# A change to a kernel

A Trainium2 kernel in raw Bass. Each change is traced through the code before it is run; then its result is given, and at the end why.

## The inputs

From the reference program:

~~~python
D_MODEL = 1024
BATCH = 1
SEQ = 1024
DEPTH = 2
DEC_BATCH = 1
DEC_SEQ = 32
PAST_LEN = 256
CHUNK = 64
N_AB_LAYERS = (DEPTH + 1) // 2
N_C_LAYERS = DEPTH // 2
A_WIDTH = D_MODEL // 2
B_WIDTH = D_MODEL // 2
B_GROUPS = 8
B_HEAD_DIM = B_WIDTH // B_GROUPS
GMLP_CHUNK = 128
CONV_A_WIDTH = 31
C_WIDTH = D_MODEL
CONV_C_WIDTH = 3
D_FF = 2816
CONV_F_WIDTH = 3
EPS = 1e-6
kernel_name = "hybrid_streaming_conv_gmlp_encoder_step"
_drawn_inputs = setup_inputs
def setup_inputs(seed: int = 0) -> dict:
    key = jax.random.key(seed)
    ks = jax.random.split(key, 24)
    nrm = jax.random.normal
    f32 = jnp.float32
    d = D_MODEL
    return {
        "x_prompt": nrm(ks[0], (BATCH, SEQ, d), f32),
        "x_sample": nrm(ks[1], (DEC_BATCH, DEC_SEQ, d), f32),
        "state_conv_a": 0.5 * nrm(ks[2], (N_AB_LAYERS, DEC_BATCH, CONV_A_WIDTH - 1, A_WIDTH), f32),
        "state_conv_c": nrm(ks[3], (N_C_LAYERS, DEC_BATCH, CONV_C_WIDTH - 1, C_WIDTH), f32),
        "state_ffn": nrm(ks[4], (DEPTH, DEC_BATCH, CONV_F_WIDTH - 1, D_FF), f32),
        "norm_mix": 1.0 + 0.05 * nrm(ks[5], (DEPTH, d), f32),
        "norm_ffn": 1.0 + 0.05 * nrm(ks[6], (DEPTH, d), f32),
        "norm_final": 1.0 + 0.05 * nrm(ks[7], (d,), f32),
        "w_in_ab": nrm(ks[8], (N_AB_LAYERS, d, 2 * A_WIDTH + 2 * B_WIDTH), f32) * d ** -0.5,
        "conv_a_w": nrm(ks[9], (N_AB_LAYERS, CONV_A_WIDTH, A_WIDTH), f32) * CONV_A_WIDTH ** -0.5,
        "conv_a_b": 0.02 * nrm(ks[10], (N_AB_LAYERS, A_WIDTH), f32),
        "ln_a_g": 1.0 + 0.05 * nrm(ks[11], (N_AB_LAYERS, A_WIDTH), f32),
        "ln_a_b": 0.02 * nrm(ks[12], (N_AB_LAYERS, A_WIDTH), f32),
        "ln_v_g": 1.0 + 0.05 * nrm(ks[13], (N_AB_LAYERS, B_WIDTH), f32),
        "ln_v_b": 0.02 * nrm(ks[14], (N_AB_LAYERS, B_WIDTH), f32),
        "ws_b": nrm(ks[15], (N_AB_LAYERS, B_GROUPS, GMLP_CHUNK, GMLP_CHUNK), f32) * GMLP_CHUNK ** -0.5,
        "bs_b": 1.0 + 0.05 * nrm(ks[16], (N_AB_LAYERS, B_GROUPS, GMLP_CHUNK), f32),
        "w_out_ab": nrm(ks[17], (N_AB_LAYERS, A_WIDTH + B_WIDTH, d), f32) * (A_WIDTH + B_WIDTH) ** -0.5,
        "w_in_c": nrm(ks[18], (N_C_LAYERS, d, 3 * C_WIDTH), f32) * d ** -0.5,
        "conv_c_w": nrm(ks[19], (N_C_LAYERS, CONV_C_WIDTH, C_WIDTH), f32) * CONV_C_WIDTH ** -0.5,
        "w_out_c": nrm(ks[20], (N_C_LAYERS, C_WIDTH, d), f32) * C_WIDTH ** -0.5,
        "w_up": nrm(ks[21], (DEPTH, d, 2 * D_FF), f32) * d ** -0.5,
        "conv_f_w": nrm(ks[22], (DEPTH, CONV_F_WIDTH, D_FF), f32) * CONV_F_WIDTH ** -0.5,
        "w_down": nrm(ks[23], (DEPTH, D_FF, d), f32) * D_FF ** -0.5,
    }
def setup_inputs(seed=0):
    import zlib
    import numpy as np
    out = dict(_drawn_inputs(seed))
    spreads = {}
    factors = {'conv_a_b': 2.819, 'ln_a_b': 5.895, 'ln_v_b': 3.01}
    for name, (base, spread) in spreads.items():
        noise = np.random.default_rng([zlib.crc32(name.encode()), seed]).standard_normal(out[name].shape)
        drawn = base * np.exp(spread * noise) if base else spread * noise
        out[name] = __import__('jax').numpy.asarray(drawn.astype(out[name].dtype))
    for name, factor in factors.items():
        out[name] = (out[name] * factor).astype(out[name].dtype)
    return out
~~~

## The kernel

This version passes the check below. Parts that the changes do not touch are left out, as marked.

~~~python
import numpy as np
import concourse.bass as bass
from concourse import mybir
from contextlib import ExitStack
F32 = mybir.dt.float32
F32R = mybir.dt.float32r
ALU = mybir.AluOpType
ACT = mybir.ActivationFunctionType
P = 128
D = 1024
SEQ = 1024
DEC = 32
DFF = 2816
AW = 512
TAPS_A = 31
EPS = 1e-6
KD = D // P
SAMPLE = SEQ
COLS = SEQ + DEC
# ... lines 20 to 22 left out
GAP = 2
GAP_COLS = COLS + GAP
ROW_TILES = 9
FF_TILES = DFF // P
FF_BLOCKS = FF_TILES // 2
# ... lines 28 to 44 left out
AB_SLABS = 24
# ... lines 46 to 51 left out
AB_JOBS = 40
# ... lines 53 to 60 left out
C_JOBS = C_UPS + 24
KP = KD // 2
HALF = COLS // 2
PART = HALF // 2
HALF_PROMPT = SEQ - HALF
X_B11, X_T1, X_B21, X_B22, X_T2, X_T3, X_T4 = (HALF * i for i in range(7))
X_B12 = X_T1
KP_COLS = 7 * HALF
GROUPS = 7
# ... lines 70 to 72 left out
UNITS = []
# ... lines 74 to 77 left out
FF_DONE = 2 * FF_BLOCKS * GROUPS + 8 * FF_BLOCKS
FF_EVAC = 2 * FF_BLOCKS * 4 + 8 * FF_BLOCKS
FIRST = ("pair", 0, 0)
# ... lines 81 to 86 left out
DONE0 = _starts(AB_JOBS, FF_DONE, C_JOBS)
# ... lines 88 to 98 left out
def group_done(p, b, q, i):
    return _unit_at(p, DONE0, GROUPS, 8, ("pair", b, q)) + i + 1
# ... lines 101 to 107 stand in the diff
    return _unit_at(p, EVAC0, 4, 8, ("pair", b, q)) + which
def down_read(p, b, m):
    return _unit_at(p, EVAC0, 4, 8, ("down", b)) + m + 1
def step_of(p, unit, i=0):
    return _unit_at(p, STEP0, GROUPS, 2, unit) + i - (0 if unit == FIRST else GROUPS - FIRST_ENTRIES)
def pos_of(p, unit, i=0):
    at = _unit_at(p, POS0, GROUPS, 4, unit) + (i if unit[0] == "pair" else 2 * i)
    return at - (0 if unit == FIRST else GROUPS - FIRST_POS)
def slab_of(p, unit, i=0):
    return _unit_at(p, SLAB0, 2, 2, unit) + i
def _tables():
    released, last_step = [], []
    after = []
# ... lines 121 to 132 left out
        for unit in UNITS:
# ... lines 134 to 146 left out
    at, after = DONE0[2], []
# ... lines 148 to 159 left out
LOADED = [16 * (1 + sum(raw_slot(i) == raw_slot(n) for i in range(n))) for n in range(N_SLABS)]
def evacuated(job):
    return job + 1 if job < JOB_V[0] else job - 7
def c_done(job):
# ... lines 164 to 173 stand in the diff
    with ExitStack() as ctx:
        place_at = [1152]
        def place(name, cols, dt=F32):
# ... lines 177 to 182 left out
        def sem(name):
            return ctx.enter_context(nc.semaphore(name))
        x, _ = place("x", KD * COLS)
        xs_hi, xs_hi_at = place("xs_hi", KP * KP_COLS, F32R)
        xs_lo, xs_lo_at = place("xs_lo", KP * KP_COLS, F32R)
# ... lines 188 to 193 left out
        r_rows, _ = place("r_rows", COLS)
        sumsq = r_rows
# ... lines 196 to 230 left out
        psum = ctx.enter_context(nc.psum_tensor("psum", [P, 8, 512], F32))
        def cst(name, at, n=1):
            at += OFF[name]
            return const[:, at:at + n] if at < AB_CONST else ab_const[:, at - AB_CONST:at - AB_CONST + n]
        x_t = x[:].rearrange("p (m n) -> p m n", m=KD)
# ... lines 236 to 245 left out
        GW = GAP_COLS + 2
        conv_in = [work[:, 0:GW], tail_hi[:, 0:GW]]
        conv_out = [work[:, GW:GW + GAP_COLS], tail_hi[:, GW:GW + GAP_COLS]]
        at = GW + GAP_COLS
        prod = [work[:, at:at + COLS], work[:, at + COLS:at + 2 * COLS]]
        factor = conv_in[0][:, 2:2 + COLS]
        c_factor = [prod[1], tail_hi[:, 2 * GW:2 * GW + COLS]]
        c_prod = [prod[0], tail_lo[:, 0:COLS]]
        slots_hi = overlay("slots_hi", act_hi_at, 0, 2 * COLS)
        slots_lo = overlay("slots_lo", act_lo_at, 0, 2 * COLS)
# ... lines 256 to 267 stand in the diff
        tmp = [work[:, i * COLS:(i + 1) * COLS] for i in range(2)]
        tap_prod = [raw[:, 2 * SLAB:2 * SLAB + AO_COLS], work[:, 2 * COLS:2 * COLS + AO_COLS]]
# ... lines 270 to 274 left out
        at = ROW_TILES * AW
# ... lines 276 to 284 left out
        def half(ap, i):
            return ap[:, i * HALF:(i + 1) * HALF]
        def xs(buf, kp, which, cols=HALF):
            at = kp * KP_COLS + which
            return buf[:, at:at + cols]
        def normed_tile(buf, m):
            return xs(buf, m // 2, X_B21 if m % 2 else X_B11, COLS)
        def ring(p, unit, i=0):
# ... lines 293 to 328 left out
        tile_done = sem("tile_done")
        tile_evacuated = sem("tile_evacuated")
        xg_hi_ready = sem("xg_hi_ready")
        xg_ready = sem("xg_ready")
        square_ready = sem("square_ready")
        squares_summed = sem("squares_summed")
# ... lines 335 to 337 left out
        r_spread = sem("r_spread")
# ... lines 339 to 355 left out
        early_sum = sem("early_sum")
# ... lines 357 to 377 left out
        silu_done = sem("silu_done")
# ... lines 379 to 384 stand in the diff
        t1_ready = sem("t1_ready")
        t2_ready = sem("t2_ready")
        t3_ready = sem("t3_ready")
        t4_ready = sem("t4_ready")
        part_copied = sem("part_copied")
# ... lines 390 to 392 left out
        stored = sem("stored")
        block = ctx.enter_context(nc.Block())
        @block.sync
        def _(sp):
            def load_slab(n):
                sp.dma_start(raw_at(n), slabs[n:n + 1, :, :].rearrange("s p n -> p (s n)")).then_inc(
                    raw_loaded[raw_slot(n)], 16)
            def load_slabs(first, end):
                for n in range(first, end):
                    before = n - 2 if n < AB_SLABS else n - 4
                    sp.wait_ge(weights_ready, LAST_STEP[before] + 1)
                    load_slab(n)
            def load_x(m):
                sp.dma_start(x_t[:, m, :], x_in[m * P:(m + 1) * P, :]).then_inc(x_loaded[m], 16)
            load_slab(0)
            gains = slice(OFF["gain"], OFF["gain"] + 5 * KD)
            sp.dma_start(const[:, gains], consts_in[:, gains]).then_inc(gains_loaded, 16)
# ... lines 410 to 413 left out
            sp.dma_start(ab_const, consts_in[:, AB_CONST:N_CONST]).then_inc(ab_const_loaded, 16)
            load_slabs(2, 4)
# ... lines 416 to 422 stand in the diff
            load_slabs(4, 14)
            sp.wait_ge(v_sample_ready, 2)
            sp.dma_start(v_out, lnv_g).then_inc(v_stored, 16)
            load_slabs(14, 18)
            sp.wait_ge(tile_evacuated, evacuated(JOB_S[3]))
            sp.wait_ge(v_stored, 16)
            sp.wait_ge(a_conv_done, 6)
# ... lines 430 to 462 left out
        def _(pe):
# ... lines 464 to 519 left out
            def phase_start(p):
                slab = SLAB0[p]
                early, late = (4, 6) if p == 0 else (0, 5)
                up_job(p, 0, slab, 0, fresh=True)
# ... lines 524 to 530 stand in the diff
                up_part(1, ring1, range(late, KD)).then_inc(tile_done, 1)
            def turn_v(c):
# ... lines 533 to 646 left out
            def first_pair(p):
                s = p // 2
                n = 2 * FF_BLOCKS * s
                def weights(i):
                    pe.wait_ge(weights_ready, step_of(p, FIRST, i) + 1)
# ... lines 652 to 655 left out
                def gate_tile(kps, first_bank, x_even, x_odd):
                    for kp in kps:
# ... lines 658 to 660 left out
                        last = block_product(a12, x_odd, first_bank, kp, False, kp == KP - 1)
                    last.then_inc(tile_done, 1)
                gate_tile(range(KP - 1), x_bank, X_B11, X_B21)
                pe.wait_ge(tile_evacuated, EVAC0[p])
# ... lines 665 to 671 stand in the diff
                    last = block_product(a21, X_B11, Z_BANK, kp, kp == 0, False)
                last.then_inc(tile_done, 1)
                pe.wait_ge(part_copied, 3 * n + 1)
                for kp in range(KP):
                    last = block_product(a21, X_B12, x_bank, kp, kp == 0, False)
                last.then_inc(tile_done, 1)
                a22 = weights(3)
                for kp in range(KP):
                    block_product(a22, X_B21, Z_BANK, kp, False, kp == KP - 1)
                rms_spread(p, psum[:, Y_BANK, 300:300 + ROW_REST])
                for kp in range(KP):
                    last = block_product(a22, X_B22, x_bank, kp, False, kp == KP - 1)
                last.then_inc(tile_done, 1)
            def pair(p, b, q):
# ... lines 686 to 690 left out
                def weights(i):
                    pe.wait_ge(weights_ready, step_of(p, unit, i) + 1)
                    return ring(p, unit, i)
                def combined(ready):
                    if second:
                        pe.wait_ge(ready, KP * (s + 1))
# ... lines 697 to 774 left out
            for m in range(KD):
# ... lines 776 to 787 left out
                    last = down_tile(m % 2, slab, m % 2 * 4 + k, k, k, 4)
# ... lines 789 to 795 stand in the diff
                                            one[:], start=True, stop=True)
# ... lines 797 to 830 left out
        def _(pool):
# ... lines 832 to 838 left out
            def split_lo(step, slab, src):
                pool.wait_ge(weights_hi, step + 1)
                nc.gpsimd.tensor_tensor(w_lo[:, slab], src, w_hi[:, slab].bitcast(F32),
                                        ALU.subtract).then_inc(weights_ready, 1)
            def split_lo_halves(step, slab, src):
# ... lines 844 to 846 left out
                nc.gpsimd.tensor_tensor(w_lo[:, b], src[:, ENTRY:SLAB], w_hi[:, b].bitcast(F32),
                                        ALU.subtract).then_inc(weights_ready, 1)
            def lo(p, n):
                split_lo(LAST_STEP[n], plain_ring(p, n), raw_at(n))
            def entry_lo(p, b, q, *entries):
                for i in entries:
                    split_lo(step_of(p, ("pair", b, q), i), ring(p, ("pair", b, q), i), entry(p, b, q, i))
# ... lines 854 to 860 stand in the diff
                pool.wait_ge(mean_sq_ready, p + 1)
                nc.gpsimd.tensor_tensor(r_col[:, 0:ROW_TILES], mean_sq[:, 0:ROW_TILES], minus_half[:, 0:ROW_TILES],
                                        ALU.pow).then_inc(r_col_ready, 1)
            def pool_taps(c, first, end):
                for i in range(first, end):
# ... lines 866 to 875 left out
                    nc.gpsimd.tensor_tensor(pool_sum[c % 2], a, tap_prod[(POOL_TAPS * c + i) % 2],
                                            ALU.add).then_inc(a_pool_sum, 1)
            def row_rstd(n):
# ... lines 879 to 905 stand in the diff
                    else:
                        for i in range(2):
                            split_lo_halves(step_of(p, unit, i), ring(p, unit, i), raw_at(slab_of(p, unit, i)))
            lo(0, 0)
            lo(0, 1)
# ... lines 911 to 930 left out
            n0 = SLAB0[2]
# ... lines 932 to 963 left out
        def _(act):
# ... lines 965 to 976 left out
            def entry_hi(p, b, q, *entries):
                unit = ("pair", b, q)
                sums = 4 * ((2 * FF_BLOCKS - 1) * (p // 2) + 2 * b + q - 1)
                for i in entries:
                    act.wait_ge(tile_done, RELEASED[pos_of(p, unit, i) - RING])
                    if i in (0, 5) or unit == FIRST:
                        n = slab_of(p, unit, 1 if i == 0 or i == 1 else 0)
                        act.wait_ge(raw_loaded[raw_slot(n)], LOADED[n])
                    elif i > 1:
                        act.wait_ge(sums_ready, sums + (3, 2, 1, 0, 4)[i - 2])
                    nc.scalar.activation(w_hi[:, ring(p, unit, i)], entry(p, b, q, i),
                                         ACT.Copy).then_inc(weights_hi, 1)
            def hi(n):
                split_hi(0, n)
            def xg_high(p, m):
                nc.scalar.activation(hi_t[:, m, :], x_t[:, m, :], ACT.Identity,
                                     scale=cst("gain", p * KD + m)).then_inc(xg_hi_ready, 1)
# ... lines 994 to 997 left out
            def tap_products(c, first, end):
                for i in range(first, end):
# ... lines 1000 to 1007 left out
                    nc.scalar.activation(tap_prod[(POOL_TAPS * c + i) % 2], a_in[c][:, k:k + AO_COLS], ACT.Identity,
                                         scale=cst("conv_a_w", c * TAPS_A + k)).then_inc(a_tap_product, 1)
# ... lines 1010 to 1063 left out
            def v_norm():
                act.wait_ge(neg_mean_ready, 1)
                for t in reversed(range(ROW_TILES)):
                    n = P if t < 8 else DEC
                    nc.scalar.activation(v_rows[0:n, t, :], v_rows[0:n, t, :], ACT.Identity,
                                         scale=rstd[0:n, t:t + 1],
# ... lines 1070 to 1104 left out
            def a_silu(c):
                act.wait_ge(a_normed, c + 1)
                nc.scalar.activation(a_out[c], a_out[c], ACT.Silu, scale=cst("ln_a_g", c),
                                     bias=cst("ln_a_b", c)).then_inc(a_silu_done, 1)
            a_silu(0)
            a_silu(1)
            for c in range(4):
# ... lines 1112 to 1119 left out
                nc.scalar.activation(ah[c][:, SAMPLE:SAMPLE + DEC], a_out[c][:, AO_SAMPLE:AO_SAMPLE + DEC],
                                     ACT.Copy).then_inc(act_hi_ready, 1)
            def last_down(p, n0, read):
                for m in range(KD):
                    if m in (0, 2, 4):
                        split_hi(p - 1, n0 + 1 + m // 2)
# ... lines 1126 to 1159 stand in the diff
                nc.scalar.activation(g[:, at + PART:2 + SEQ], psum[:, Y_BANK + 1, 0:split],
# ... lines 1161 to 1177 stand in the diff
                    nc.scalar.activation(xs(xs_hi, kp, X_T1), t1[kp], ACT.Copy).then_inc(t1_hi, 1)
            def hidden_hi(p, b, q):
                a = ACT0[p] + 2 * b + q
                act.wait_ge(product_done, a - ACT0[1] + 1)
                if b == FF_BLOCKS - 1:
                    act.wait_ge(tile_done, group_done(p, b, 1, GROUPS - 1))
                elif b >= 1:
                    act.wait_ge(tile_done, down_done(p, b - 1, KD - 1))
                slot = q + (2 if b == FF_BLOCKS - 1 else 0)
                nc.scalar.activation(ah[slot], prod[q], ACT.Copy).then_inc(act_hi_ready, 1)
            def silu_gate(p, b, q):
                l = p // 2
# ... lines 1190 to 1197 stand in the diff
            def pair(p, at):
                unit, before, after = UNITS[at], UNITS[at - 1], UNITS[at + 1]
# ... lines 1200 to 1204 left out
                if before == FIRST:
                    entry_hi(p, b, q, 2)
                    t1_high(p)
                    entry_hi(p, b, q, 3)
                else:
                    entry_hi(p, b, q, *((2, 3) if before[0] == "down" else (3,)))
                act.wait_ge(tile_done, group_done(p, b, q, 0))
# ... lines 1212 to 1219 stand in the diff
                if q == 0 and b >= 2:
                    hidden_hi(p, b - 1, 1)
                if before[0] == "pair":
                    silu_gate(p, before[1], before[2])
                entry_hi(p, b, q, 5)
                act.wait_ge(tile_done, group_done(p, b, q, 2))
# ... lines 1226 to 1232 stand in the diff
                    hidden_hi(p, 0, 1)
                if after[0] == "pair":
                    entry_hi(p, after[1], after[2], 0, 1, 2)
                else:
                    down_hi(p, after[1], 0)
            def down(p, at):
                unit, before = UNITS[at], UNITS[at - 1]
# ... lines 1240 to 1246 left out
                after = UNITS[at + 1]
# ... lines 1248 to 1259 left out
            n0 = SLAB0[2]
# ... lines 1261 to 1281 left out
            for c in range(3):
                cols = chunk(c)
                for m in range(KD):
                    act.wait_ge(tile_evacuated, FINAL_EVAC + KD * c + m + 1)
                    nc.scalar.activation(end_square[m][:, cols], x_t[:, m, cols],
                                         ACT.Square).then_inc(square_ready, 1)
                    if m >= DVE_Y:
                        act.wait_ge(square_ready, KD * (4 + c) + m + 1)
                        nc.scalar.activation(x_t[:, m, cols], x_t[:, m, cols], ACT.Identity,
                                             scale=cst("gain", 4 * KD + m)).then_inc(x_scaled, 1)
        @block.vector
        def _(dve):
# ... lines 1294 to 1299 left out
            def times_r(done, pset, out):
                dve.wait_ge(tile_done, done)
                dve.tensor_tensor(wide(out), wide_banks(pset), wide(r_rows), ALU.mult)
# ... lines 1303 to 1319 stand in the diff
                dve.scalar_tensor_tensor(lo_t[:, m, :], x_t[:, m, :], cst("gain", p * KD + m),
                                         hi_t[:, m, :].bitcast(F32), ALU.mult,
                                         ALU.subtract).then_inc(xg_ready, 1)
            def add_down(done, before, pset, m, loaded=None):
# ... lines 1324 to 1326 left out
                dve.wait_ge(tile_evacuated, before)
                dve.tensor_tensor(wide(x_t[:, m, :]), wide_banks(pset), wide(x_t[:, m, :]), ALU.add)
                dve.tensor_tensor(x_t[:, m, chunk(2)], rest_bank(pset), x_t[:, m, chunk(2)],
                                  ALU.add).then_inc(tile_evacuated, 1)
# ... lines 1331 to 1359 left out
            def conv_more(t, par, w_at, w_name, k):
                dve.wait_ge(conv_tap, t * 3 + k)
                dve.scalar_tensor_tensor(conv_out[par], conv_in[par][:, k:k + GAP_COLS], cst(w_name, w_at + k),
                                         conv_out[par], ALU.mult, ALU.add).then_inc(conv_tap, 1)
            def low(out, src, high):
                return dve.tensor_tensor(out, src, high.bitcast(F32), ALU.subtract)
# ... lines 1366 to 1368 left out
            for m in range(KD):
# ... lines 1370 to 1376 stand in the diff
            rms(0)
            def ab_times_r(job, out):
                times_r(job + 1, job % 2, out)
            def tap(c, k):
                if k < DVE_TAPS:
                    w = cst("conv_a_w", c * TAPS_A + k)
                    src = a_in[c][:, k:k + SEQ]
                if k == 0:
# ... lines 1385 to 1388 left out
                    dve.tensor_scalar(conv_acc, src, w, b, ALU.mult, ALU.add).then_inc(a_tap, 1)
                elif k < DVE_TAPS:
                    dve.wait_ge(a_tap, DVE_TAPS * c + k)
                    dve.scalar_tensor_tensor(conv_acc, src, w, conv_acc, ALU.mult, ALU.add).then_inc(a_tap, 1)
                else:
# ... lines 1394 to 1399 left out
                    part = pool_sum[c % 2]
# ... lines 1401 to 1548 left out
            def sums(p, b, q, which, s1_free=None):
                unit = ("pair", b, q)
                u, g = slab_of(p, unit, 0), slab_of(p, unit, 1)
                n = 4 * ((2 * FF_BLOCKS - 1) * (p // 2) + 2 * b + q - 1)
                a11, a12, a21, a22 = raw_half(g, 0), raw_half(g, 1), raw_half(u, 0), raw_half(u, 1)
                if which == 1:
                    dve.wait_ge(raw_loaded[raw_slot(u)], LOADED[u])
                    dve.wait_ge(raw_loaded[raw_slot(g)], LOADED[g])
                    if s1_free is not None:
                        dve.wait_ge(weights_ready, s1_free + 1)
                    dve.tensor_tensor(s1, a21, a22, ALU.add).then_inc(sums_ready, 1)
                    dve.tensor_tensor(a21, a21, a11, ALU.subtract).then_inc(sums_ready, 1)
                elif which == 2:
                    dve.wait_ge(weights_ready, step_of(p, unit, 0) + 1)
                    dve.wait_ge(sums_ready, n + 2)
                    dve.tensor_tensor(a11, s1, a11, ALU.subtract).then_inc(sums_ready, 1)
                else:
                    dve.wait_ge(weights_ready, step_of(p, unit, 1) + 1)
                    dve.wait_ge(sums_ready, n + 3)
                    dve.tensor_tensor(a12, a12, a11, ALU.subtract).then_inc(sums_ready, 1)
            def normed_low(p, m):
                dve.wait_ge(xg_hi_ready, KD * p + m + 1)
                dve.scalar_tensor_tensor(normed_tile(xs_lo, m), x_t[:, m, :], cst("gain", p * KD + m),
                                         normed_tile(xs_hi, m).bitcast(F32), ALU.mult,
                                         ALU.subtract).then_inc(xg_ready, 1)
            def last_down(p, add):
                for m in range(KD):
# ... lines 1576 to 1602 stand in the diff
                    low(xs(xs_lo, kp, X_T1), t1[kp], xs(xs_hi, kp, X_T1)).then_inc(t1_ready, 1)
            def clear_history(*buffers):
                for g in buffers:
                    dve.memset(g[:, 0:2], 0.0)
            def hidden_lo(p, b, q):
# ... lines 1608 to 1610 left out
                low(al[slot], prod[q], ah[slot]).then_inc(act_ready, 1)
            def pair_number(p, b, q):
                return 2 * FF_BLOCKS * (p // 2) + 2 * b + q
# ... lines 1614 to 1642 stand in the diff
                conv_tap_k(p, 0, 0, 2)
            def gate_second_half(p, b, q):
# ... lines 1645 to 1647 left out
                at = 2 + HALF
# ... lines 1649 to 1652 left out
                dve.tensor_tensor(g[:, 2 + SAMPLE + GAP:2 + GAP_COLS], psum[:, x_bank + 1, split:PART],
                                  r_rows[:, SAMPLE:COLS], ALU.mult).then_inc(tile_evacuated, 1)
# ... lines 1655 to 1668 left out
            def pair(p, at):
                unit, before, after = UNITS[at], UNITS[at - 1], UNITS[at + 1]
# ... lines 1671 to 1682 left out
                def c11():
                    dve.wait_ge(tile_done, group_done(p, b, q, 1))
                    dve.wait_ge(product_done, ACT0[p] - ACT0[1] + 2 * b + q)
                    dve.wait_ge(part_copied, 3 * n + 1)
                    p1 = first_p1 if before == FIRST else half(prod[q], 1)
                    dve.tensor_tensor(two(g0), halves_of(Y_BANK), two(p1), ALU.add).then_inc(tile_evacuated, 1)
                    dve.wait_ge(tile_evacuated, pair_read(p, b, q, C11_READ))
                    dve.tensor_tensor(g0, g0, r_rows[:, 0:HALF], ALU.mult).then_inc(gate_scaled, 1)
                def c22():
                    dve.wait_ge(tile_done, group_done(p, b, q, 4))
                    dve.wait_ge(part_copied, 3 * n + 3)
                    dve.tensor_tensor(two(half(prod[q], 1)), halves_of(x_bank), two(half(prod[q], 1)),
                                      ALU.add).then_inc(tile_evacuated, 1)
                def c21():
                    dve.wait_ge(tile_done, group_done(p, b, q, 5))
# ... lines 1698 to 1705 stand in the diff
                    sums(p, after[1], after[2], 2)
                else:
                    if leads:
                        sums(p, after[1], after[2], 1, step_of(p, unit, 4))
                    if follows:
                        product(p, before[1], before[2])
# ... lines 1712 to 1719 left out
                dve.tensor_tensor(prod[q], prod[q], r_rows[:], ALU.mult).then_inc(up_scaled, 1)
# ... lines 1721 to 1724 left out
            def down(p, at):
                unit, before, after = UNITS[at], UNITS[at - 1], UNITS[at + 1]
# ... lines 1727 to 1828 left out
                    dve.scalar_tensor_tensor(x_t[:, m, cols], x_t[:, m, cols], cst("gain", 4 * KD + m),
                                             r_rows[:, cols], ALU.mult, ALU.mult).then_inc(y_ready, 1)
# ... lines 1831 to 1854 left out
def _pack(inputs):
# ... lines 1856 to 1865 left out
    def down(w, row, n_k, s):
        n_m = 8 // n_k
        part = w[row:row + n_k * P, s * n_m * P:(s + 1) * n_m * P]
# ... lines 1869 to 1879 left out
        for unit in UNITS:
# ... lines 1881 to 1887 left out
    for half in range(2):
# ... lines 1889 to 1898 left out
    parts = {
# ... lines 1900 to 1943 left out
~~~

## The check

Each version is built for the chip and then run in the instruction-level simulator with its race detector on. The run must end, and the outputs must be finite and agree with the reference within bounds. A version can fail by a data race, a semaphore race, a deadlock, NaN or inf, wrong values, a read of memory that it has not written, or a refusal by the build. The simulator fills memory that was never written with NaN and refuses most reads of bytes that still belong to an earlier tile.

## Change 1, to the kernel above

~~~diff
--- before.py
+++ after.py
@@ -101,7 +101,7 @@
 def down_done(p, b, m):
     return _unit_at(p, DONE0, GROUPS, 8, ("down", b)) + m + 1
 C11_READ, C22_READ, C21_READ, C12_READ = 1, 2, 3, 4
-FIRST_UP_READ = 2
+FIRST_UP_READ = 3
 def pair_read(p, b, q, which):
     if (b, q) == (0, 1):
         which = {C22_READ: 1, C21_READ: 2, C11_READ: 3, C12_READ: 4}[which]
@@ -164,10 +164,8 @@
     return DONE0[2] + job + 1
 def c_read(job):
     return EVAC0[2] + job + 1
-EARLY = [3, 6, 3, 6, 3, 3, 3]
-LATE = [KD - 1 - n for n in EARLY]
-EARLY0 = [sum(EARLY[:k]) for k in range(8)]
-LATE0 = [sum(LATE[:k]) for k in range(8)]
+POOL_SUMS = 3
+DVE_SUMS = KD - POOL_SUMS - 1
 ACT0 = [0, 8, 8 + FF_TILES, 8 + FF_TILES + KD]
 CONV0 = [None, 0, FF_TILES, FF_TILES + KD]
 def build(nc, x_in, slabs, consts_in, mix_in, bs_in, lnv_in, y_out, a_state, c_state, f_state, v_out):
@@ -256,12 +254,11 @@
         def quarter(buf, i):
             return buf[:, i * HALF:(i + 1) * HALF]
         t1 = [quarter(slots_hi, kp) for kp in range(KP)]
-        t2 = [quarter(slots_lo, 0), prod[1][:, 0:HALF]] * 2
-        t3 = [quarter(slots_lo, 1), prod[1][:, HALF:COLS]] * 2
-        t4 = [quarter(slots_lo, 2), conv_out[0][:, 0:HALF], quarter(slots_lo, 2), quarter(slots_lo, 2)]
-        b11 = [quarter(slots_lo, 3), conv_out[0][:, HALF:COLS]] * 2
+        b11 = [quarter(slots_lo, kp) for kp in range(KP)]
         first_p1 = quarter(slots_lo, 2)
         first_factor = slots_lo[:, 0:COLS]
+        b22, t3 = conv_out[0][:, 0:HALF], conv_out[0][:, HALF:COLS]
+        t2, t4 = prod[1][:, 0:HALF], prod[1][:, HALF:COLS]
         t_sq = [sumsq[:]] + [conv_in[0][:, 0:COLS], prod[0]] * 4
         a_in = [(tail_hi, tail_lo)[c // 2][:, c % 2 * A_COLS:(c % 2 + 1) * A_COLS] for c in range(4)]
         a_out = [a[:, 0:AO_COLS] for a in a_in]
@@ -379,6 +376,8 @@
         y_ready = sem("y_ready")
         sums_ready = sem("sums_ready")
         b11_made = sem("b11_made")
+        b22_made = sem("b22_made")
+        t1_made = sem("t1_made")
         t_made = sem("t_made")
         t_hi = sem("t_hi")
         t1_hi = sem("t1_hi")
@@ -416,7 +415,7 @@
             others = slice(5 * KD, AB_CONST)
             sp.dma_start(const[:, others], consts_in[:, others]).then_inc(const_loaded, 16)
             sp.wait_ge(xg_ready, KD)
-            sp.wait_ge(squares_summed, LATE0[1])
+            sp.wait_ge(squares_summed, DVE_SUMS)
             sp.dma_start(mix_w, mix_in.rearrange("p (g i) -> p g i", g=8)).then_inc(mix_loaded, 16)
             sp.dma_start(mix_b, bs_in.rearrange("p (c i) -> p c i", c=4)).then_inc(mix_loaded, 16)
             sp.dma_start(lnv, lnv_in).then_inc(mix_loaded, 16)
@@ -524,7 +523,7 @@
                 (banks_free if p == 0 else c_banks_free)(1)
                 ring1 = slab_ready(p, slab + 1)
                 up_part(1, ring1, range(0, early))
-                pe.wait_ge(squares_summed, LATE0[p + 1])
+                pe.wait_ge(squares_summed, DVE_SUMS * (p + 1))
                 rms_stats(p, psum[:, 0, CH + 2:CH + 2 + ROW_TILES])
                 up_part(1, ring1, range(early, late))
                 rms_spread(p, psum[:, 0, CH + 30:CH + 30 + ROW_REST])
@@ -665,7 +664,7 @@
                 gate_tile(range(KP - 1), Y_BANK, X_B12, X_B22)
                 gate_tile([KP - 1], x_bank, X_B11, X_B21)
                 gate_tile([KP - 1], Y_BANK, X_B12, X_B22)
-                pe.wait_ge(squares_summed, LATE0[p + 1])
+                pe.wait_ge(squares_summed, DVE_SUMS * (p + 1))
                 rms_stats(p, psum[:, 7, 0:ROW_TILES])
                 a21 = weights(2)
                 for kp in range(KP):
@@ -789,7 +788,7 @@
                 last.then_inc(tile_done, 1)
             ffn(3)
             def chunk_stats(c):
-                pe.wait_ge(squares_summed, LATE0[5 + c])
+                pe.wait_ge(squares_summed, DVE_SUMS * (5 + c))
                 for t, (at, rows) in enumerate(FINAL_ROWS[c]):
                     n = 4 * c + t
                     last = nc.tensor.matmul(psum[0:rows, 7, n:n + 1], sumsq[:, at:at + rows],
@@ -854,7 +853,7 @@
             def early_squares(k, p, m, parts=square, cols=slice(0, COLS)):
                 pool.wait_ge(square_ready, KD * p + m + 1)
                 if m > 1:
-                    pool.wait_ge(early_sum, EARLY0[k] + m - 1)
+                    pool.wait_ge(early_sum, POOL_SUMS * k + m - 1)
                 nc.gpsimd.tensor_tensor(sumsq[:, cols], (parts[0] if m == 1 else sumsq)[:, cols],
                                         parts[m][:, cols], ALU.add).then_inc(early_sum, 1)
             def r_of_frames(p):
@@ -879,27 +878,28 @@
                 pool.wait_ge(var_ready, n)
                 nc.gpsimd.tensor_tensor(rstd, var_eps, minus_half[:, 0:ROW_TILES], ALU.pow).then_inc(rstd_ready, 1)
             def last_down(p, n0):
-                for kp in range(3):
-                    lo(p - 1, n0 + 1 + kp)
-                    early_squares(p, p, 2 * kp + 1, t_sq)
-                    early_squares(p, p, 2 * kp + 2, t_sq)
+                s = p // 2
+                lo(p - 1, n0 + 1)
+                early_squares(p, p, 1, t_sq)
+                lo(p - 1, n0 + 2)
+                early_squares(p, p, 2, t_sq)
+                t4_lo(s, 0)
+                early_squares(p, p, 3, t_sq)
+                lo(p - 1, n0 + 3)
+                t4_lo(s, 1)
+                entry_lo(p, 0, 0, 0, 1)
+                if p == 1:
+                    pool.wait_ge(stored, 16)
+                t4_lo(s, 2)
+                entry_lo(p, 0, 0, 2, 3)
+                t4_lo(s, 3)
             def t4_lo(s, kp):
                 pool.wait_ge(t_hi, 3 * (KP * s + kp) + 3)
-                nc.gpsimd.tensor_tensor(xs(xs_lo, kp, X_T4), t4[kp], xs(xs_hi, kp, X_T4).bitcast(F32),
+                nc.gpsimd.tensor_tensor(xs(xs_lo, kp, X_T4), t4, xs(xs_hi, kp, X_T4).bitcast(F32),
                                         ALU.subtract).then_inc(t4_ready, 1)
             def ffn(p):
-                s = p // 2
-                entry_lo(p, 0, 0, 0, 1, 2, 3)
-                if p == 1:
-                    pool.wait_ge(stored, 16)
-                t4_lo(s, 0)
-                t4_lo(s, 1)
                 r_of_frames(p)
-                entry_lo(p, 0, 1, 0)
-                t4_lo(s, 2)
-                entry_lo(p, 0, 1, 1)
-                t4_lo(s, 3)
-                entry_lo(p, 0, 1, *range(2, GROUPS))
+                entry_lo(p, 0, 1, *range(GROUPS))
                 for unit in UNITS[2:]:
                     if unit[0] == "pair":
                         entry_lo(p, unit[1], unit[2], *range(GROUPS))
@@ -1126,34 +1126,40 @@
                     act.wait_ge(tile_evacuated, read(m))
                     nc.scalar.activation(normed_tile(xs_hi, m), x_t[:, m, :], ACT.Identity,
                                          scale=cst("gain", p * KD + m)).then_inc(xg_hi_ready, 1)
-                    if m > 2:
-                        act.wait_ge(early_sum, EARLY0[p] + m - 2)
+                    if m > 5:
+                        act.wait_ge(squares_summed, DVE_SUMS * p + m - 5)
+                    elif m > 2:
+                        act.wait_ge(early_sum, POOL_SUMS * p + m - 2)
                     nc.scalar.activation(t_sq[m], x_t[:, m, :], ACT.Square).then_inc(square_ready, 1)
+                    if m % 2:
+                        make_b22(p, m // 2)
+                    elif m:
+                        t_high(p, m // 2 - 1)
                     if m == 5:
                         entry_hi(p, 0, 0, 0, 1)
                 entry_hi(p, 0, 0, 2, 3)
-            def make_b11(p, kp):
-                s = p // 2
-                if kp == 0:
-                    act.wait_ge(tile_done, DONE0[p])
-                elif kp > 1:
-                    act.wait_ge(t_made, 4 * (KP * s + kp - 2) + 1)
-                nc.scalar.activation(b11[kp], half(x_t[:, 2 * kp, :], 0), ACT.Identity,
-                                     scale=cst("gain", p * KD + 2 * kp)).then_inc(b11_made, 1)
+            def make_b22(p, kp):
+                if kp:
+                    act.wait_ge(t_made, 3 * (KP * (p // 2) + kp) - 2)
+                nc.scalar.activation(b22, half(x_t[:, 2 * kp + 1, :], 1), ACT.Identity,
+                                     scale=cst("gain", p * KD + 2 * kp + 1)).then_inc(b22_made, 1)
+            def make_b11(p):
+                act.wait_ge(tile_done, DONE0[p])
+                for kp in range(KP):
+                    nc.scalar.activation(b11[kp], half(x_t[:, 2 * kp, :], 0), ACT.Identity,
+                                         scale=cst("gain", p * KD + 2 * kp)).then_inc(b11_made, 1)
             def t_high(p, kp):
-                made = 4 * (KP * (p // 2) + kp)
-                for i, (at, t) in enumerate(((X_T2, t2), (X_T3, t3), (X_T4, t4))):
-                    act.wait_ge(t_made, made + 2 + i)
-                    nc.scalar.activation(xs(xs_hi, kp, at), t[kp], ACT.Copy).then_inc(t_hi, 1)
+                made = 3 * (KP * (p // 2) + kp)
+                for i, (at, t) in enumerate(((X_T3, t3), (X_T2, t2), (X_T4, t4))):
+                    act.wait_ge(t_made, made + 1 + i)
+                    nc.scalar.activation(xs(xs_hi, kp, at), t, ACT.Copy).then_inc(t_hi, 1)
             def first_pair(p):
                 g = conv_in[0]
                 split = HALF_PROMPT - PART
-                make_b11(p, 0)
-                make_b11(p, 1)
-                t_high(p, 0)
-                make_b11(p, 2)
+                make_b11(p)
+                t_high(p, KP - 1)
                 act.wait_ge(tile_done, group_done(p, 0, 0, GATE_DONE))
-                act.wait_ge(squares_summed, LATE0[p + 1])
+                act.wait_ge(squares_summed, DVE_SUMS * (p + 1))
                 nc.scalar.activation(two(g[:, 2:2 + HALF]), halves_of(X_BANKS[0]), ACT.Copy).then_inc(part_copied, 1)
                 at = 2 + HALF
                 nc.scalar.activation(g[:, at:at + PART], psum[:, Y_BANK, 0:PART], ACT.Copy)
@@ -1161,17 +1167,12 @@
                                      ACT.Copy).then_inc(part_copied, 1)
                 nc.scalar.activation(g[:, 2 + SAMPLE + GAP:2 + GAP_COLS], psum[:, Y_BANK + 1, split:PART],
                                      ACT.Copy).then_inc(part_copied, 1)
-                entry_hi(p, 0, 1, 0)
-                t_high(p, 1)
-                make_b11(p, 3)
-                t_high(p, 2)
-                entry_hi(p, 0, 1, 1)
+                entry_hi(p, 0, 1, 0, 1)
                 act.wait_ge(r_spread, p + 1)
                 nc.scalar.activation(r_rows[:, 0:1024], psum[:, 6:8, :].rearrange("p a b -> p (a b)"),
                                      ACT.Copy).then_inc(r_ready, 1)
                 nc.scalar.activation(r_rows[:, 1024:COLS], psum[:, Y_BANK, 300:300 + ROW_REST],
                                      ACT.Copy).then_inc(r_ready, 1)
-                t_high(p, 3)
             def t1_high(p):
                 act.wait_ge(tile_done, group_done(p, 0, 0, FIRST_DONE))
                 for kp in range(KP):
@@ -1190,8 +1191,6 @@
                 t = CONV0[p] + 2 * b + q
                 f = factor if (b, q) != (0, 0) else first_factor
                 act.wait_ge(conv_tap, t * 3 + 3)
-                if (b, q) == (0, 0):
-                    act.wait_ge(t2_ready, KP * (l + 1))
                 nc.scalar.activation(f[:, 0:SEQ], conv_out[0][:, 0:SEQ], ACT.Silu)
                 nc.scalar.activation(f[:, SAMPLE:COLS], conv_out[0][:, SAMPLE + GAP:GAP_COLS],
                                      ACT.Silu).then_inc(silu_done, 1)
@@ -1212,8 +1211,7 @@
                 if b >= 1:
                     act.wait_ge(act_ready, ACT0[p] + 2 * (b - 1) + q + 1)
                 else:
-                    act.wait_ge(t3_ready, KP * (s + 1))
-                    act.wait_ge(t4_ready, KP * (s + 1))
+                    act.wait_ge(t1_made, KP * (s + 1))
                 p1 = first_p1 if before == FIRST else half(prod[q], 1)
                 nc.scalar.activation(two(p1), halves_of(x_bank), ACT.Copy).then_inc(part_copied, 1)
                 entry_hi(p, b, q, 4)
@@ -1226,7 +1224,9 @@
                 nc.scalar.activation(two(half(prod[q], 0)), halves_of(x_bank), ACT.Copy).then_inc(part_copied, 1)
                 entry_hi(p, b, q, 6)
                 act.wait_ge(tile_done, group_done(p, b, q, 3))
-                if before != FIRST:
+                if before == FIRST:
+                    act.wait_ge(t4_ready, KP * (s + 1))
+                else:
                     act.wait_ge(tile_evacuated, pair_read(p, b, q, C11_READ))
                 nc.scalar.activation(two(half(prod[q], 1)), halves_of(Z_BANK), ACT.Copy).then_inc(part_copied, 1)
                 if q == 0 and b == 1:
@@ -1303,17 +1303,15 @@
                 dve.tensor_tensor(out[:, chunk(2)], rest_bank(pset), r_rows[:, chunk(2)],
                                   ALU.mult).then_inc(tile_evacuated, 1)
             def late_squares(k, p, m, parts=square, cols=slice(0, COLS)):
-                n, first = LATE0[k], EARLY[k] + 1
+                n = DVE_SUMS * k
                 dve.wait_ge(square_ready, KD * p + m + 1)
-                part = parts[first][:, cols]
-                if m > first:
-                    if m > first + 1:
-                        dve.wait_ge(squares_summed, n + m - first - 1)
-                    dve.tensor_tensor(part, part, parts[m][:, cols], ALU.add).then_inc(squares_summed, 1)
+                if m > 5:
+                    dve.wait_ge(squares_summed, n + m - 5)
+                part = parts[4][:, cols]
+                dve.tensor_tensor(part, part, parts[m][:, cols], ALU.add).then_inc(squares_summed, 1)
                 if m == KD - 1:
-                    if m > first:
-                        dve.wait_ge(squares_summed, n + m - first)
-                    dve.wait_ge(early_sum, EARLY0[k + 1])
+                    dve.wait_ge(squares_summed, n + 3)
+                    dve.wait_ge(early_sum, POOL_SUMS * (k + 1))
                     dve.tensor_tensor(sumsq[:, cols], sumsq[:, cols], part, ALU.add).then_inc(squares_summed, 1)
             def xg_low(p, m):
                 dve.wait_ge(xg_hi_ready, KD * p + m + 1)
@@ -1370,7 +1368,7 @@
                 xg_low(0, m)
             for m in range(5, KD):
                 late_squares(0, 0, m)
-            dve.wait_ge(squares_summed, LATE0[1])
+            dve.wait_ge(squares_summed, DVE_SUMS)
             for c in range(4):
                 dve.memset(a_in[c][:, 0:HA], 0.0).then_inc(glu_written, 1)
             dve.wait_ge(pad_cleared, 1)
@@ -1576,27 +1574,48 @@
                     add(m)
                     if m >= 1:
                         normed_low(p, m - 1)
-                    if m >= 6:
-                        late_squares(p, p, m - 1, t_sq)
+                    if m in (2, 4, 6):
+                        combine(p, m // 2 - 1)
+                    if m in (3, 5):
+                        combined_low(p, m // 2 - 1)
+                    if m >= 5:
+                        square_sum(p, m - 1)
                 normed_low(p, KD - 1)
+                square_sum(p, KD - 1)
+                combined_low(p, 2)
+            def square_sum(p, m):
+                dve.wait_ge(square_ready, KD * p + m + 1)
+                if m == POOL_SUMS + 1:
+                    dve.wait_ge(early_sum, POOL_SUMS * (p + 1))
+                else:
+                    dve.wait_ge(squares_summed, DVE_SUMS * p + m - POOL_SUMS - 1)
+                dve.tensor_tensor(sumsq[:], sumsq[:], t_sq[m], ALU.add).then_inc(squares_summed, 1)
             def combine(p, kp):
-                s = p // 2
-                made, hi_at = 4 * (KP * s + kp), 3 * (KP * s + kp)
+                n = KP * (p // 2) + kp
                 x_e, x_o = x_t[:, 2 * kp, :], x_t[:, 2 * kp + 1, :]
                 g_e, g_o = cst("gain", p * KD + 2 * kp), cst("gain", p * KD + 2 * kp + 1)
-                dve.wait_ge(b11_made, KP * s + kp + 1)
-                dve.scalar_tensor_tensor(t1[kp], half(x_e, 1), g_e, b11[kp], ALU.mult, ALU.subtract).then_inc(t_made, 1)
-                dve.wait_ge(t_made, made + 1)
-                dve.scalar_tensor_tensor(t2[kp], half(x_o, 1), g_o, t1[kp], ALU.mult, ALU.subtract).then_inc(t_made, 1)
-                dve.wait_ge(t_made, made + 2)
-                dve.scalar_tensor_tensor(t3[kp], half(x_e, 0), g_e, t2[kp], ALU.mult, ALU.subtract).then_inc(t_made, 1)
-                if kp >= 2:
-                    dve.wait_ge(t4_ready, KP * s + (1, 3)[kp - 2])
-                dve.scalar_tensor_tensor(t4[kp], half(x_o, 0), g_o, t2[kp], ALU.mult, ALU.subtract).then_inc(t_made, 1)
-                dve.wait_ge(t_hi, hi_at + 1)
-                low(xs(xs_lo, kp, X_T2), t2[kp], xs(xs_hi, kp, X_T2)).then_inc(t2_ready, 1)
-                dve.wait_ge(t_hi, hi_at + 2)
-                low(xs(xs_lo, kp, X_T3), t3[kp], xs(xs_hi, kp, X_T3)).then_inc(t3_ready, 1)
+                dve.wait_ge(b22_made, n + 1)
+                if kp:
+                    dve.wait_ge(t3_ready, n)
+                    dve.wait_ge(t2_ready, n)
+                dve.scalar_tensor_tensor(t3, half(x_e, 1), g_e, b22, ALU.mult, ALU.subtract).then_inc(t_made, 1)
+                dve.wait_ge(t_made, 3 * n + 1)
+                dve.scalar_tensor_tensor(t2, half(x_e, 0), g_e, t3, ALU.mult, ALU.subtract).then_inc(t_made, 1)
+                dve.wait_ge(t_made, 3 * n + 2)
+                if kp:
+                    dve.wait_ge(t4_ready, n)
+                dve.scalar_tensor_tensor(t4, half(x_o, 0), g_o, t2, ALU.mult, ALU.subtract).then_inc(t_made, 1)
+            def combined_low(p, kp):
+                n = KP * (p // 2) + kp
+                dve.wait_ge(t_hi, 3 * n + 1)
+                low(xs(xs_lo, kp, X_T3), t3, xs(xs_hi, kp, X_T3)).then_inc(t3_ready, 1)
+                dve.wait_ge(t_hi, 3 * n + 2)
+                low(xs(xs_lo, kp, X_T2), t2, xs(xs_hi, kp, X_T2)).then_inc(t2_ready, 1)
+            def make_t1(p):
+                for kp in range(KP):
+                    dve.wait_ge(b11_made, KP * (p // 2) + kp + 1)
+                    dve.scalar_tensor_tensor(t1[kp], half(x_t[:, 2 * kp, :], 1), cst("gain", p * KD + 2 * kp), b11[kp],
+                                             ALU.mult, ALU.subtract).then_inc(t1_made, 1)
             def t1_low(p):
                 for kp in range(KP):
                     dve.wait_ge(t1_hi, KP * (p // 2) + kp + 1)
@@ -1614,29 +1633,27 @@
             def first_pair(p):
                 n = pair_number(p, 0, 0)
                 g = conv_in[0]
-                late_squares(p, p, KD - 1, t_sq)
-                dve.wait_ge(squares_summed, LATE0[p + 1])
+                dve.wait_ge(squares_summed, DVE_SUMS * (p + 1))
                 clear_history(g)
-                combine(p, 0)
-                combine(p, 1)
+                combine(p, KP - 1)
+                sums(p, 0, 1, 1)
+                combined_low(p, KP - 1)
+                make_t1(p)
                 mean_square(p, psum[:, 7, 0:ROW_TILES])
-                sums(p, 0, 1, 1)
-                combine(p, 2)
                 sums(p, 0, 1, 2)
-                combine(p, 3)
+                sums(p, 0, 1, 3)
                 dve.wait_ge(r_ready, 2 * (p + 1))
+                dve.wait_ge(part_copied, 3 * n + 3)
+                dve.tensor_tensor(g[:, 2:2 + SEQ], g[:, 2:2 + SEQ], r_rows[:, 0:SEQ], ALU.mult).then_inc(tile_evacuated, 1)
+                sample = g[:, 2 + SAMPLE + GAP:2 + GAP_COLS]
+                dve.tensor_tensor(sample, sample, r_rows[:, SAMPLE:COLS], ALU.mult).then_inc(tile_evacuated, 1)
                 dve.wait_ge(tile_done, group_done(p, 0, 0, FIRST_DONE))
                 for i, bank in enumerate((Z_BANK, X_BANKS[0])):
                     dve.tensor_tensor(two(half(prod[0], i)), halves_of(bank), two(half(r_rows[:], i)),
                                       ALU.mult).then_inc(tile_evacuated, 1)
-                sums(p, 0, 1, 3)
                 t1_low(p)
-                dve.wait_ge(part_copied, 3 * n + 3)
-                dve.tensor_tensor(g[:, 2:2 + SEQ], g[:, 2:2 + SEQ], r_rows[:, 0:SEQ], ALU.mult).then_inc(tile_evacuated, 1)
-                sample = g[:, 2 + SAMPLE + GAP:2 + GAP_COLS]
-                dve.tensor_tensor(sample, sample, r_rows[:, SAMPLE:COLS], ALU.mult).then_inc(tile_evacuated, 1)
                 dve.wait_ge(tile_evacuated, pair_read(p, 0, 0, C12_READ))
-                dve.wait_ge(t4_ready, KP * (p // 2) + 2)
+                dve.wait_ge(t3_ready, KP * (p // 2 + 1))
                 at_f = p // 2 * FF_TILES
                 conv_start(CONV0[p], 0, at_f * 3, "conv_f_w", at_f * 2, "state_f", new_f, at_f * 4)
                 conv_tap_k(p, 0, 0, 1)
@@ -1698,8 +1715,8 @@
                     dve.tensor_tensor(two(half(prod[q], 0)), halves_of(Z_BANK), two(half(prod[q], 0)),
                                       ALU.add).then_inc(tile_evacuated, 1)
                 if before == FIRST:
+                    sums(p, after[1], after[2], 1, step_of(p, unit, 4))
                     c22()
-                    sums(p, after[1], after[2], 1, step_of(p, unit, 4))
                     c21()
                     product(p, 0, 0)
                     c11()
~~~

### Trace

1. Inventory, in diff order.
 - `FIRST_UP_READ` goes from 2 to 3. The `EARLY`/`LATE` tables become `POOL_SUMS = 3` and `DVE_SUMS = 4`.
 - `b11` takes four `slots_lo` quarters. Single buffers `b22`, `t3` sit in `conv_out[0]` and `t2`, `t4` in `prod[1]`.
 - New semaphores are `b22_made` and `t1_made`. The sync and tensor waits on `squares_summed` are restated.
 - Pool: `early_squares`, `last_down` and `t4_lo` change, and the `stored` wait moves.
 - Scalar: `last_down` gains `make_b22`/`t_high`, `make_b11` runs as one block, and several waits change in `first_pair`, `silu_gate` and `pair`.
 - Vector: `square_sum`, `combine`, `combined_low` and `make_t1` are new or rewritten, `first_pair` is reordered, and `sums` precedes `c22` in the pair after FIRST.

2. Sum counts. In phases 0, 2 and the final ones, `late_squares` adds m=5,6,7 and then `sumsq`, which makes 4. In phases 1 and 3, `square_sum` runs for m=4..7, also 4. Pool makes 3 for each k. The totals 4(p+1), 4(5+c) and 3(k+1) match every printed wait. The old table differed only in the entries that held 6.

3. Square buffers. Odd `t_sq` entries are `conv_in[0]`; even ones after 0 are `prod[0]`. Could scalar overwrite an unread square?
 - m=3 waits `early_sum` 3p+1 (m=1 read), m=4 waits 3p+2, and m=5 waits 3p+3.
 - m=6 waits `squares_summed` 4p+1 (m=4 read), and m=7 waits 4p+2.
 - `square_sum(4)` waits `early_sum` 3(p+1), and m=5 waits 4p+1. Every reuse has its reader's count.

4. Values. `t3` = B12−B22, `t2` = B11−t3 and `t4` = B21−t2. The old chain gave T2 = B22−B12+B11, T3 = B11−T2 = B12−B22 and T4 = B21−T2. These are identical. `t_high` now writes T3, T2, T4 and the low parts wait 3n+1, 3n+2, 3n+3 in that order, so each tag meets its own buffer.

5. Reuse of the single buffers, n = 4s+kp.
 - `b22` at kp=1, s=0 waits `t_made` 1, meaning the first t3 has read it. At kp=3 it waits 7.
 - `t3` and `t2` wait `t3_ready` n and `t2_ready` n. Each low follows its `t_hi` wait, so scalar has read too.
 - `t4` waits `t4_ready` n, and `t4_lo` waits `t_hi` 3n+3. At s=1, kp=0 all counts continue from 4 and 12. No buffer is overwritten early.

6. Does the interleaving deadlock in `last_down`?
 - Vector m=2 `combine(0)` needs `b22_made` 1 from scalar m=1. Scalar m=2 `t_high(0)` needs only that combine.
 - Vector m=3 needs `t_hi` 2. Pool has `lo(n0+2)` before `t4_lo(0)`, enough slabs for down tiles 2 to 5. `lo(n0+3)`, for tiles 6 and 7, needs `t_hi` 3 and square 3, both independent of tile 6.
 - Vector m=4 needs `t4_ready` 1. Vector m=6 needs `t4_ready` 2, which comes after `t_high(1)` at scalar m=4.
 - Vector m=7 `square_sum(6)` needs scalar m=6, which waits sum 4p+1 from vector m=5. The tail `combined_low(2)` needs `t_high(2)` at scalar m=6.
 - `combine(3)` needs `t4_ready` 3, behind `stored` and entries 0, 1, whose high halves come at scalar m=5. No cycle appears.

7. Who frees `slots_lo` and `slots_hi`? `make_b11` waits `tile_done` `DONE0[p]`, so the down tiles have read the activations. `make_t1` waits each `b11_made`. `first_p1` overwrites quarter 2 only after `t1_made` 4(s+1). `first_factor` over quarters 0 and 1 comes later on the same scalar stream. The removed `t2_ready` wait guarded an old t2 quarter there, which no longer exists.

8. `t1_high` reads `t1` with no `t1_made` wait. Previously `t_high(3)` covered it. Is it a race? Before it, scalar runs `entry_hi(p, b, q, 2)`, which waits `sums_ready` sums+3. That increment belongs to `sums(p, 0, 1, 2)`, issued after `make_t1` on vector. The Trainium skill states that vector's queue is strict FIFO, and that a held-back operation does not start until the pipeline empties. Its same-engine read warning concerns a following vector reader; here a scalar reader waits for a later vector completion. `r_spread`, through `mean_square`, is a second such chain. The read is ordered.

9. `prod[1]` and `conv_out[0]` afterwards. `conv_start` follows `t3_ready` 4(s+1), so t3 and b22 are finished. Half 0 of `prod[1]` is written after the `t1_made` wait, issued behind `combined_low(3)`. Half 1 holds t4, which Pool also reads, and the new `t4_ready` 4(s+1) wait precedes that copy. `c22` follows `part_copied` 3n+3.

10. PSUM release. Vector now emits two gate scalings, then Z, then X0. Evacuation 3 is therefore the Z read. Is 3 too low where 2 used to mean both up reads? In the next pair, scalar reads its other x bank and then Z at group 3, so Z is the first up bank needed, and 3 covers it. X0 has count 4. The line using `FIRST_UP_READ` is left out. `C12_READ` = 4 still covers all four before the convolution.

11. Vector order in `first_pair`. `sums` 2 needs low entry 0 of (0,1), and `sums` 3 needs entry 1. Scalar makes both high parts before waiting for `r_spread`. Pool reaches them after `r_of_frames`, which `mean_square` has already fed. In the following pair, `sums` before `c22` needs low entry 4. Its high part follows the p1 copy of group 0, while `c22` needs group 4. Nothing waits backwards.

12. `stored` now follows `t4_lo` 0 and 1. Their targets are `xs_lo` columns 3168–3696 and 6864–7392, both inside the first 8448. kp=2 starts T4 at 10560 and has the wait. But T2 and T3 of kp=2 (9504–10560) are written by vector with no such wait, where the old `combine(2)` inherited one through `t4_ready`. The source of the stored DMA is left out. No printed line puts it in that range, so this stays a risk, not a finding.

13. Earlier use of `work`. `b22` is first written after `read(1)`, and a down tile needs all its activations, so products of the previous phase are finished. `tap_prod[1]` starts at 2112 and was consumed before them. The new operands are all SBUF, legal for scalar, vector and Pool.

14. Weighing. Counts, algebra and wait chains close. The riskiest new access is scalar's unguarded-looking read of `t1`, closed by the `sums_ready` wait in `entry_hi` for entry 2. The residual risks are the unseen users of `FIRST_UP_READ` and the location of the stored source. The forecast is a pass.

Verdict before the run: it passes the check (chance of passing: 77 in 100).

### Result

The version failed with a data race.

~~~text
PsumBankConflict: PSUM bank conflict (core 0): PE WRITE(psum) and the earlier Activation READ(psum) both use PSUM bank 2, partitions 0-31, and nothing orders them: the earlier instruction is Activation instruction #256 and engine PE is only synchronized with Activation instructions through #255.
Prior Instruction I-18072 : ACT Activation out=[dt.float32@work_58_set+530:[[4230, 128], [1, 264]]] in=[dt.float32@psum_set+1024:[[4096, 128], [1, 264]], 0, 1, 0] func=ActivationFunctionType.Copy 
Current Instruction I-2747 :  PE Matmult out=[dt.float32@psum_set+1324:[[4096, 128], [1, 32]]] in=[dt.float32@ident_60_set:[[128, 128], [1, 32]], dt.float32@r_col_64_set+8:[[12, 128], [0, 128]]] start_tensor_calc=True stop_tensor_calc=True tile_size=(128, 128) tile_position=(0, 0)  update:S[r_spread]++1
~~~

## Trying a fix

In `first_pair`, the tensor engine's `rms_spread` writes bank 2, column 300. Scalar's copy out of `psum[:, Y_BANK, 0:PART]` into `g` (output offset 530, 264 columns) is #256. The tensor queue waits only `part_copied` 3n+1, set by the copy before it, hence "through #255". Formerly `combine(p, 1)` waited for `t_hi` counts from scalar's `t_high(p, 1)`, which followed all gate copies, and `mean_square` came after; `mean_sq_ready` and `r_col_ready` carried that order onward. The change moved that `t_high` into `last_down` and placed `t_high(p, KP - 1)` before the copies, so nothing ahead of `mean_square` covers them. One repair is to order #256 before the spread. The next copy's increment, 3n+2, does so directly, without delaying vector; the other `rms_spread`, in `phase_start`, has no such copies.

~~~diff
--- before.py
+++ after.py
@@ -678,4 +678,5 @@
                 for kp in range(KP):
                     block_product(a22, X_B21, Z_BANK, kp, False, kp == KP - 1)
+                pe.wait_ge(part_copied, 3 * n + 2)
                 rms_spread(p, psum[:, Y_BANK, 300:300 + ROW_REST])
                 for kp in range(KP):
~~~

Count 3n+2 comes from the scalar copy after #256, so the bank 2 read is complete before the spread. That copy needs only finished gate products and the square sums, so the wait closes no cycle, and the later 3n+3 increment follows the counted ones on scalar. The remaining risk lies in code after this point, mainly the left-out use of `FIRST_UP_READ` and orderings that the old chain also carried. A pass is more likely than not. Chance of passing: 80 in 100.

The patched version passed the check.

The run confirms that ordering #256, the `Y_BANK` copy, before the spread clears the reported conflict; the patched version was not run on a chip. The patch cures the fault. Count 3n+2 also waits for the `Y_BANK + 1` copy because #256 has no increment, so the spread gives up any overlap with both. "Without delaying vector" holds only for a direct wait: vector waits for `r_ready`, which scalar raises after `r_spread`. "Needs only finished gate products and the square sums" is also too narrow, because that copy stands in scalar's queue behind `t_high(p, KP - 1)`, which waits for vector's `combine` and through it for Pool. The tensor queue's earlier wait for 3n+1 already depended on all of that, so the new wait still closes no cycle. The bodies of `mean_square` and `rms_spread` are left out, so the links through `mean_sq_ready` and `r_col_ready` are only partly printed. The statement that `phase_start` "has no such copies" rests partly on left-out lines. No printed line shows another place to mend.

## Why change 1 failed

The deciding rule is the Trainium skill's, on its PSUM page: order two engines by bank and quadrant, even at disjoint columns. The passing kernel had a second protection: Pool ran `t4_lo(s, 1)`, with its `t_hi` wait, before `r_of_frames(p)`. On a chip an overlap would raise `PSUM_COLLISION` and could corrupt the read. Several block products precede the spread, so overlap may be rare; not run.

The trace in hindsight. No step visited `rms_spread` in PE's `first_pair`. Step 10 dealt with PSUM release only through the evacuation counts, and step 11 wrote "Pool reaches them after `r_of_frames`, which `mean_square` has already fed" as a deadlock argument. It did not ask what that shorter chain had been ordering. Step 14's claim that the wait chains close was therefore false.

The printed code showed the gap. The diff also moves `t4_lo(s, 1)` out of Pool's `ffn` into `last_down`, where its `t_hi` wait no longer implies the copies. Steps 2, 3 and 5 recount correctly, and step 8's chain through `sums_ready` holds. Step 12's open question about `stored` did not show up: the patched version keeps the same order and passed.

To carry over. When a change moves work ahead of PSUM copies, or takes waits out from before a producer such as `r_of_frames`, list the other engine's later writes to each copied bank and quadrant and find a wait that still covers the last copy from it, disjoint columns included.
